# A change to a kernel

A Trainium2 kernel in Tile. Each change is traced through the code before it is run; then its result is given, and at the end why.

## The inputs

From the reference program:

~~~python
D_MODEL = 1024
BATCH = 1
SEQ = 1024
DEPTH = 1
DEC_BATCH = 8
DEC_SEQ = 1
PAST_LEN = 256
PAGE_SIZE = 128
N_HEADS = 16
HEAD_DIM = 64
KV_HEADS = 4
Q_PER_KV = N_HEADS // KV_HEADS
ATTN_SCALE = HEAD_DIM ** -0.5
IDX_HEADS = 8
IDX_DIM = 64
IDX_SCALE = IDX_DIM ** -0.5
IDX_W_SCALE = IDX_HEADS ** -0.5
TOPK_MAX = 256
QBLK = 128
D_SGU = D_MODEL
SGU_GROUPS = 8
SGU_CH = D_SGU // SGU_GROUPS
CHUNK = 128
D_FF = 4 * D_MODEL
PLE_DIM = 256
EPS = 1e-6
IN_SPLITS = (N_HEADS * HEAD_DIM, KV_HEADS * HEAD_DIM, KV_HEADS * HEAD_DIM,
             IDX_HEADS * IDX_DIM, IDX_DIM, IDX_HEADS, D_SGU, D_SGU, D_MODEL, D_MODEL)
IN_WIDTH = sum(IN_SPLITS)
kernel_name = "dsa_gmlp_gated_hybrid_step"
_first_inputs = setup_inputs
_narrow_inputs = setup_inputs
~~~

The reference program's inputs, by name, type and shape:

~~~text
x_prompt: float32 [1, 1024, 1024]
x_sample: float32 [8, 1, 1024]
cache_k: float32 [1, 20, 128, 4, 64]
cache_v: float32 [1, 20, 128, 4, 64]
cache_kidx: float32 [1, 20, 128, 64]
page_table: int32 [8, 2]
p_prompt: float32 [1, 1, 1024, 256]
p_sample: float32 [1, 8, 1, 256]
g_mix: float32 [1, 1024]
w_in: float32 [1, 1024, 6216]
g_q: float32 [1, 64]
g_k: float32 [1, 64]
g_sgu: float32 [1, 1024]
w_s: float32 [1, 8, 128, 128]
b_s: float32 [1, 8, 128]
w_o: float32 [1, 1024, 1024]
g_ffn: float32 [1, 1024]
w_up: float32 [1, 1024, 4096]
w_down: float32 [1, 4096, 1024]
g_ple: float32 [1, 1024]
w_pg: float32 [1, 1024, 1024]
w_p: float32 [1, 256, 1024]
~~~

## The kernel

This version passes the check below. Parts that the changes do not touch are left out, as marked.

~~~python
from contextlib import ExitStack
import concourse.bass as bass
import concourse.tile as tile
from concourse import mybir
from concourse._compat import with_exitstack
from concourse.masks import make_identity
F32 = mybir.dt.float32
F32R = mybir.dt.float32r
I32 = mybir.dt.int32
AF = mybir.ActivationFunctionType
ALU = mybir.AluOpType
PSUM = bass.MemoryType.PSUM
DRAM = bass.MemoryType.DRAM
P = 128
D = 1024
S = 1024
NB = 8
T = S + NB
G = T // 3
KC = D // P
NT = S // P
HQ = 16
HKV = 4
HD = 64
HI = 8
PAST = 256
NPG = 2
LD = PAST + 1
TOPK = 256
TOPK_D = 64
FFB = 8
EPS = 1e-6
NSLOT = 37
BUDGET = {"q": 3000.0, "k": 3000.0, "v": 3000.0, "ga": 3000.0, "vb": 3000.0, "u": 3000.0}
TAKEN = -3.2e38
FUTURE = -3.0e38
BETWEEN = -3.1e38
HIDE = -1e30
GROUPS = [(0, G), (G, 2 * G), (2 * G, 3 * G)]
LATE = [(TOPK, TOPK + (T - TOPK) // 2), (TOPK + (T - TOPK) // 2, T)]
@with_exitstack
def step_kernel(ctx, tc, xT, pT, w_in, w_o, w_up, w_down, w_pg, w_p, gv, gqk, wsT, b_s,
                cache_k, cache_v, cache_ki, pages, yT, kT, kiT, v_nat, vn_nat, vnsT):
    nc = tc.nc
    pe, act, dve, pool, sp = nc.tensor, nc.scalar, nc.vector, nc.gpsimd, nc.sync
    cst = ctx.enter_context(tc.tile_pool(name="cst", bufs=1))
    big = ctx.enter_context(tc.tile_pool(name="slots", bufs=1))
    sml = ctx.enter_context(tc.tile_pool(name="small", bufs=1))
    ps = ctx.enter_context(tc.tile_pool(name="ps", bufs=1, space=PSUM))
    drm = ctx.enter_context(tc.tile_pool(name="drm", bufs=1, space=DRAM))
    ctx.enter_context(tc.manual_schedule())
    def slot(name, shape=(P, T), dt=F32):
        return big.tile(list(shape), dt, name=name, tag="s", bufs=NSLOT)
    def part(name):
        return big.tile([P, G], F32, name=name, tag="part", bufs=3)
    def wide(name, dt=F32):
        return big.tile([P, KC, T], dt, name=name, tag="wide", bufs=1)
    def small(name, shape, dt=F32, bufs=1):
        return sml.tile(list(shape), dt, name=name, tag=name, bufs=bufs)
    def bank(name):
        return ps.tile([P, 512], F32, name=name, tag="mm", bufs=4)
    def bank2(name):
        return ps.tile([P, 1024], F32, name=name, tag="big", bufs=2)
# ... lines 64 to 66 left out
    debt = [0.0]
    def later(n, fn):
        deferred.append([n, fn])
    def pump(ns):
        debt[0] += ns
        while debt[0] > 0 and background:
            try:
                ns = next(background[0])
# ... lines 75 to 84 left out
    def drip():
        if tiny:
            tiny.pop(0)()
    def tick(ns=0.0):
        for gen in list(paced):
            if next(gen, None) is None:
                paced.remove(gen)
        due = []
        for d in deferred:
            d[0] -= 1
            if d[0] <= 0:
                due.append(d)
        for d in due:
            deferred.remove(d)
            d[1]()
        while tiny:
            drip()
        pump(ns)
    def flush():
        while deferred or tiny:
            while tiny:
                drip()
            tick()
# ... lines 108 to 115 left out
    at = [0]
    def load_weight(n):
        if n < len(plan) and n not in raws:
            src, k, _ = plan[n]
            raws[n] = slot("wraw", [P, k, P])
            sp.dma_start(out=raws[n], in_=src)
    def split_weight(n):
        if n < len(plan) and n not in halves:
            load_weight(n)
            _, k, eng = plan[n]
            hi = slot("whi", [P, k, P], F32R)
            lo = slot("wlo", [P, k, P], F32R)
            act.copy(hi, raws[n])
            eng.tensor_tensor(out=lo, in0=raws[n], in1=hi.bitcast(F32), op=ALU.subtract)
            halves[n] = (hi, lo)
    def weight():
        n = at[0]
        at[0] += 1
        split_weight(n)
        if n + 1 != w_in.shape[0]:
            split_weight(n + 1)
        if not n + 1 <= w_in.shape[0] <= n + 2:
            load_weight(n + 2)
        if n + 1 < len(plan) and plan[n + 1][1] < KC:
            split_weight(n + 2)
            load_weight(n + 3)
        return halves.pop(n)
    def dense(A, groups=GROUPS, W=None, base=0):
        hi, lo = W or weight()
        n = len(A[0])
        for a, b in groups:
            p = bank("acc")
            for k in range(n):
                for w, x in ((hi, A[0]), (hi, A[1]), (lo, A[0])):
                    mm(p[:, :b - a], w[:, base + k, :], x[k][:, a:b],
                       start=(k == 0 and w is hi and x is A[0]), stop=(k == n - 1 and w is lo))
            yield a, b, p[:, :b - a]
    def dense_in_step(A, jobs, hook=None):
        n = len(A[0])
        for k in range(n):
            for (hi, lo), groups, outs in jobs:
                for w, x in ((hi, A[0]), (hi, A[1]), (lo, A[0])):
                    for (a, b), p in zip(groups, outs):
                        mm(p[:, :b - a], w[:, k, :], x[k][:, a:b],
                           start=(k == 0 and w is hi and x is A[0]), stop=(k == n - 1 and w is lo))
            if hook:
                hook(k)
        return [[(a, b, p[:, :b - a]) for (a, b), p in zip(groups, outs)] for _, groups, outs in jobs]
    def split_scaled(src, hi, lo, g):
        act.activation(hi, src, AF.Copy, scale=g)
        dve.scalar_tensor_tensor(out=lo, in0=src, scalar=g, in1=hi.bitcast(F32),
                                 op0=ALU.mult, op1=ALU.subtract)
    def inv_rms(sq, n, name, then):
        p = bank2("nst")
        act.activation(p[:, NT:NT + 1], ident[:, 0:1], AF.Copy, scale=0.0)
        def sum_tile(t):
            m = P if t < NT else NB
            mm(p[:m, t:t + 1], sq[:, t * P:t * P + m], ones, start=True, stop=True)
        def power():
            r = small(name, [P, NT + 1])
            dve.tensor_scalar(r, p[:, :NT + 1], 1.0 / n, EPS, op0=ALU.mult, op1=ALU.add)
            pool.tensor_tensor(out=r, in0=r, in1=half[:, :NT + 1], op=ALU.pow)
            then(r, p)
        for t in range(NT + 1):
            tiny.append(lambda t=t: sum_tile(t))
        tiny.append(power)
    def along_tokens(r, q, name):
        R = slot(name)
        p = bank2("rb")
        for t in range(NT):
            pe.transpose(p[:, t * P:(t + 1) * P], r[:, t:t + 1].to_broadcast([P, P]), ident)
        pe.transpose(q[:, 512:512 + NB], r[:NB, NT:NT + 1].to_broadcast([NB, P]), ident[:NB, :NB])
        act.copy(R[:, :S], p)
        act.copy(R[:, S:], q[:, 512:512 + NB])
        return R
    def across(out, col):
        n = col.shape[0]
        mm(out, col.to_broadcast([n, 64]), ident[:n, :n], start=True, stop=True)
# ... lines 194 to 196 left out
    gvt = cst.tile([P, 4, KC], F32, name="gvt")
# ... lines 198 to 203 left out
    gqkt = cst.tile([P, 2], F32, name="gqkt")
    sp.dma_start(out=gqkt, in_=gqk)
    ident = cst.tile([P, P], F32, name="ident")
    make_identity(nc, ident)
    ones = cst.tile([P, 1], F32, name="ones")
    pool.memset(ones, 1.0)
    half = cst.tile([P, 18], F32, name="half")
    pool.memset(half, -0.5)
    pair = cst.tile([P, 2], F32, name="pair")
# ... lines 213 to 234 left out
    X = (xh, xl)
    gq8 = cst.tile([P, 1], F32, name="gq8")
# ... lines 237 to 245 left out
    def index_queries(c, a, b, p):
        q0, q1 = qis[2 * c], qis[2 * c + 1]
        act.copy(q0[0:64, a:b], p[0:64])
        act.copy(q1[64:128, a:b], p[64:128])
        dve.tensor_tensor(out=q0[64:128, a:b], in0=p[0:64], in1=q0[0:64, a:b].bitcast(F32), op=ALU.subtract)
        dve.tensor_tensor(out=q1[0:64, a:b], in0=p[64:128], in1=q1[64:128, a:b].bitcast(F32), op=ALU.subtract)
        if b == T:
            dve.tensor_copy(dqi[:, c, :], p[:, b - a - NB:])
    def input_norm():
        inv_rms(accsq, D, "r_x", lambda r, p: (norm.update(r=r, p=p), later(1, input_norm_along)))
    def input_norm_along():
        norm["R"] = along_tokens(norm["r"], norm["p"], "R_x")
        norm["r2"], norm["r2w"] = small("r2", [P, NT + 1]), small("r2w", [P, NT + 1])
        dve.tensor_tensor(out=norm["r2"], in0=norm["r"], in1=norm["r"], op=ALU.mult)
        dve.tensor_scalar(norm["r2w"], norm["r2"], HI ** -0.5 * HD ** -0.5, None, op0=ALU.mult)
        later(1, index_keys)
        later(2, index_weights)
    def index_keys():
        dve.tensor_tensor(out=kis[0:64, :], in0=kraw[0:64, :], in1=norm["R"][0:64, :], op=ALU.mult)
        sp.dma_start(out=kiT, in_=kis[0:64, :])
        pool.tensor_copy(kid, kis[0:64, S:])
        kih, kil = slot("kih", dt=F32R), slot("kil", dt=F32R)
        key_split.extend([kih, kil])
        act.copy(kih[0:64, :], kis[0:64, :])
        act.copy(kih[64:128, :], kis[0:64, :])
        dve.tensor_tensor(out=kil[0:64, :], in0=kis[0:64, :], in1=kih[0:64, :].bitcast(F32), op=ALU.subtract)
        act.copy(kil[64:128, :], kil[0:64, :].bitcast(F32))
    def index_weights():
        r2w = norm["r2w"]
        p = bank2("wit")
        for t in range(NT):
            pe.transpose(p[:, t * 64:(t + 1) * 64], kraw[64:128, t * P:(t + 1) * P], ident[64:128, 64:128])
        pe.transpose(p[:NB, 512:576], kraw[64:128, S:T], ident[64:128, 64:128])
        dve.tensor_tensor(out=wi[:, :NT, :], in0=p[:, :512].rearrange("p (t c) -> p t c", c=64)[:, :, :HI],
                          in1=r2w[:, :NT].unsqueeze(2).to_broadcast([P, NT, HI]), op=ALU.mult)
        dve.tensor_tensor(out=wi[:NB, NT, :], in0=p[:NB, 512:512 + HI],
                          in1=r2w[:NB, NT:].to_broadcast([NB, HI]), op=ALU.mult)
    at[0] = 2
# ... lines 284 to 288 left out
    for a, b, p in both[1]:
        index_queries(0, a, b, p)
    later(1, input_norm)
    for c in range(1, HI // 2):
        for a, b, p in dense(X, LATE):
# ... lines 294 to 300 left out
    def mask_tile(i):
        L = (i + 1) * P
        if i not in (2, 4):
            return slot("mask", [P, L])
        if not packs:
            packs[0] = slot("mask", [P, 1024])
        return packs[0][:, :L] if i == 2 else packs[0][:, 1024 - L:]
    def score_tiles(tiles):
        behind = None
        n = 0
        for i in tiles:
            L = (i + 1) * P
            mask[i] = m = mask_tile(i)
            for h in range(HI):
# ... lines 315 to 323 left out
                def behind(m=m, rl=rl, h=h, i=i, L=L):
                    if h == 0:
                        dve.tensor_scalar(m, rl, wi[:, i, h:h + 1], None, op0=ALU.mult)
                    else:
                        dve.scalar_tensor_tensor(out=m, in0=rl, scalar=wi[:, i, h:h + 1], in1=m,
                                                 op0=ALU.mult, op1=ALU.add)
                    debt[0] -= 1.1 * L + 60
                    if h == HI - 1:
                        pool.affine_select(out=m[:, L - P:], in_=m[:, L - P:], pattern=[[-1, P]],
                                           compare_op=ALU.is_ge, fill=FUTURE, base=0, channel_multiplier=1)
                        scored.add(i)
                n += 1
                if i > 3 or n % 2 == 0:
                    yield 1
        behind()
        yield 1
    scored = set()
    def take_round(m, rows=P):
        m8 = small("m8", [P, 8], bufs=4)
        dve.max(out=m8[:rows], in_=m)
        return lambda: dve.match_replace(out=m, in_to_replace=m8[:rows], in_values=m, imm_value=TAKEN)
    steps_done = {}
    def left(tiles):
        return TOPK // 4 + 2 - steps_done.get(tiles, 0)
    def take_tiles(tiles):
        while not all(i in scored for i in tiles):
            yield None
        for _ in range(TOPK // 8):
            ns = sum(1.06 * (i + 1) * P + 70 for i in tiles)
            later_ = [take_round(mask[i]) for i in tiles]
            yield ns
            for f in later_:
                f()
            steps_done[tiles] = steps_done.get(tiles, 0) + 2
            yield ns
        for i in tiles:
            dve.tensor_scalar(mask[i], mask[i], BETWEEN, HIDE, op0=ALU.is_gt, op1=ALU.mult)
            done.add(i)
        yield 1500.0
    paced.append(score_tiles(range(2, NT)))
    pairs = [(a, a + 1) for a in range(2, NT, 2)]
    takers = {t: take_tiles(t) for t in pairs}
    background.extend(takers.values())
    msgu_d = drm.tile([P, NT, T], F32, name="msgu_d")
    sga_d = drm.tile([P, NT, T], F32, name="sga_d")
    q_d = drm.tile([P, KC, T], F32, name="q_d")
    ks_d = drm.tile([HKV // 2, P, S], F32, name="ks_d")
    def head_scale(sq, f, then=None):
        env = {}
        def clear():
            env["p"] = bank2("hst")
            act.activation(env["p"][:, 2 * NT:2 * NT + 2], ident[:, 0:2], AF.Copy, scale=0.0)
        def sums():
            for t in range(NT + 1):
                tiny.append(lambda t=t: sum_tile(t))
            tiny.append(factor)
        def sum_tile(t):
            m = P if t < NT else NB
            mm(env["p"][:m, 2 * t:2 * t + 2], sq[:, t * P:t * P + m], pair, start=True, stop=True)
        def factor():
            p = env["p"]
            rb = r2.unsqueeze(2).to_broadcast([P, NT + 1, 2])
            dve.tensor_tensor(out=f, in0=p[:, :2 * NT + 2].rearrange("p (t h) -> p t h", h=2), in1=rb, op=ALU.mult)
            dve.tensor_scalar(f, f, 1.0 / HD, EPS, op0=ALU.mult, op1=ALU.add)
            pool.tensor_tensor(out=f, in0=f, in1=half.rearrange("p (t h) -> p t h", h=2), op=ALU.pow)
        def scale():
            dve.tensor_tensor(out=f, in0=f, in1=r.unsqueeze(2).to_broadcast([P, NT + 1, 2]), op=ALU.mult)
            if then:
                then()
        later(1, clear)
        later(2, sums)
        later(4, scale)
    s_q = small("s_q", [P, HQ // 2, NT + 1, 2])
    dq = small("dq", [P, KC, NB])
    for c in range(KC):
        qc, sq = slot("qc"), slot("sq")
        for a, b, p in dense(X):
            act.copy(qc[:, a:b], p)
            act.activation(sq[:, a:b], p, AF.Square)
            tick(BUDGET["q"])
        sp.dma_start(out=q_d[:, c, :], in_=qc)
        pool.tensor_copy(dq[:, c, :], qc[:, S:])
        head_scale(sq, s_q[:, c])
    dks = [None, None]
    def key_block(c, kr, sq):
        f = small("fk", [P, NT + 1, 2], bufs=2)
        def spread():
            fx = slot("fx", [P, NT, 2, 64])
            dve.tensor_copy(fx, f[:, :NT].unsqueeze(3).to_broadcast([P, NT, 2, 64]))
            def finish():
                pb, pd = bank2("kb"), bank2("kbd")
                for t in range(NT):
                    pe.transpose(pb[:, t * P:(t + 1) * P], fx[:, t].rearrange("p a b -> p (a b)"), ident)
                for h in range(2):
                    across(pd[h * 64:(h + 1) * 64, :NB], f[:NB, NT, h:h + 1])
                ko = slot("ko")
                dve.scalar_tensor_tensor(out=ko[:, :S], in0=kr[:, :S], scalar=gqkt[:, 1:2], in1=pb,
                                         op0=ALU.mult, op1=ALU.mult)
                dve.scalar_tensor_tensor(out=ko[:, S:], in0=kr[:, S:], scalar=gqkt[:, 1:2], in1=pd[:, :NB],
                                         op0=ALU.mult, op1=ALU.mult)
                sp.dma_start(out=kT[c], in_=ko)
                ks = slot("ks")
                act.activation(ks, ko, AF.Copy, scale=gq8)
                dks[c] = small("dks", [P, NB], bufs=2)
                pool.tensor_copy(dks[c], ks[:, S:])
                sp.dma_start(out=ks_d[c], in_=ks[:, :S])
            later(1, finish)
        head_scale(sq, f, spread)
    for c in range(HKV // 2):
        kr, sq = slot("kr"), slot("sq")
        for a, b, p in dense(X):
            act.copy(kr[:, a:b], p)
            act.activation(sq[:, a:b], p, AF.Square)
            tick(BUDGET["k"])
        key_block(c, kr, sq)
    vts = []
    vdec = small("vdec", [NB, HKV * HD])
    def value_block(c, vr):
        p = bank2("vtr")
        for n in range(NT):
            pe.transpose(p[:, n * P:(n + 1) * P], vr[:, n * P:(n + 1) * P], ident)
        vt = slot("vt", [P, NT, P])
        vts.append(vt)
        dve.tensor_tensor(out=vt, in0=p.rearrange("p (n c) -> p n c", c=P),
                          in1=r[:, :NT].unsqueeze(2).to_broadcast([P, NT, P]), op=ALU.mult)
        sp.dma_start(out=v_nat[:S, c * P:(c + 1) * P].rearrange("(n p) c -> p n c", p=P), in_=vt)
        p = bank2("vtd")
        pe.transpose(p[:NB, :P], vr[:, S:], ident)
        dve.tensor_tensor(out=vdec[:, c * P:(c + 1) * P], in0=p[:NB, :P],
                          in1=r[:NB, NT:].to_broadcast([NB, P]), op=ALU.mult)
        if c:
            sp.dma_start(out=v_nat[S:], in_=vdec)
    def project_values():
        for c in range(HKV // 2):
            vr = slot("vr")
            for a, b, p in dense(X):
                act.copy(vr[:, a:b], p)
                tick(BUDGET["v"])
            later(1, lambda c=c, vr=vr: value_block(c, vr))
    od = small("od", [P, KC, NB])
    def decode():
        pt = small("pt", [P, NB * NPG], I32)
        sp.dma_start(out=pt, in_=bass.AP(tensor=pages.tensor, offset=pages.offset, ap=[[0, P], [1, NB * NPG]]))
        io = small("io", [P, 1], I32)
        pool.iota(io, pattern=[[0, 1]], base=0, channel_multiplier=1)
        pf = small("pf", [P, NB * NPG + 1])
        idx = small("idx", [P, NB * NPG], I32)
        def page(out, cache, j):
            pool.indirect_dma_start(out=out, out_offset=None, in_=cache,
                                    in_offset=bass.IndirectOffsetOnAxis(ap=idx[:, j:j + 1], axis=0))
        sel = small("sel", [64, NB, HQ])
        pool.memset(sel, 1.0)
        pool.affine_select(out=sel, in_=sel, pattern=[[-HI, NB], [0, HQ]], compare_op=ALU.is_ge, fill=0.0,
                           base=0, channel_multiplier=1)
        pool.affine_select(out=sel, in_=sel, pattern=[[HI, NB], [0, HQ]], compare_op=ALU.is_ge, fill=0.0,
                           base=HI - 1, channel_multiplier=-1)
        own = small("own", [P, NB])
        pool.memset(own, 1.0)
        pool.affine_select(out=own, in_=own, pattern=[[-HQ, NB]], compare_op=ALU.is_ge, fill=0.0,
                           base=0, channel_multiplier=1)
        pool.affine_select(out=own, in_=own, pattern=[[HQ, NB]], compare_op=ALU.is_ge, fill=0.0,
                           base=HQ - 1, channel_multiplier=-1)
        wd = drm.tile([NB, HI], F32, name="wd")
        sp.dma_start(out=wd, in_=wi[:NB, NT, :])
        wc = small("wc", [NB * HI, 1])
        sp.dma_start(out=wc, in_=wd.rearrange("b (h o) -> (b h) o", o=1))
        yield 1
        yield 1
        dve.tensor_copy(pf[:, :NB * NPG], pt)
        dve.tensor_copy(pf[:, NB * NPG:], io)
        dve.tensor_scalar(idx, pf[:, :NB * NPG], float(P), pf[:, NB * NPG:], op0=ALU.mult, op1=ALU.add)
        kib = slot("kib", [P, NB * NPG, HD])
        zqi = slot("zqi", [64, NB, NB, HI])
        pool.memset(zqi, 0.0)
        for j in range(NB * NPG):
            page(kib[:, j, :], cache_ki, j)
            if j % 2 == 1:
                for h in range(2):
                    b = j // 2
                    pool.tensor_copy(zqi[:, b, b, h::2], dqi[h * 64:(h + 1) * 64, :, b])
                yield 1
        yield 1
        while len(paced) > 1 or deferred:
            yield 1
        p = bank2("dix")
        lg = p[:, :512]
        kbs = {}
        kb2 = slot("kb", [P, 2, 2, LD])
        dw = slot("dw", [P, 4, LD])
        for b in range(NB + 1):
            if b:
                mm(lg[:NB * HI, :LD], zqi[:, b - 1].rearrange("p a c -> p (a c)"), kbs.pop(b - 1),
                   start=(b == 1), stop=(b == NB))
            if b < NB:
                kp = p[:, 512:]
                for g in range(NPG):
                    pe.transpose(kp[:HD, g * P:(g + 1) * P], kib[:, b * NPG + g, :], ident)
                kbs[b] = kb = kb2[:HD, b % 2, 0, :]
                act.copy(kb[:, :PAST], kp[:HD, :PAST])
                act.copy(kb[:, PAST:], kid[:, b:b + 1])
            yield 1
        lr = dw[:NB * HI, 3, :]
        act.activation(lr, lg[:NB * HI, :LD], AF.Relu)
        pool.tensor_scalar(lr, lr, wc, None, op0=ALU.mult)
        yield 1
        mm(p[:, 512:512 + LD], sel.rearrange("p a c -> p (a c)"), lr, start=True, stop=True)
        dm = dw[:, 0, :]
        act.copy(dm, p[:, 512:512 + LD])
        yield 1
        for n in range(TOPK_D // 8):
            take_round(dm)()
            debt[0] -= 800.0
            if n % 4 == 3:
                yield 1
        pool.tensor_scalar(dm, dm, BETWEEN, HIDE, op0=ALU.is_gt, op1=ALU.mult)
        fp = bank2("dqs")
        for h in range(HQ):
            across(fp[(h % 2) * 64:(h % 2) * 64 + 64, (h // 2) * NB:(h // 2 + 1) * NB],
                   s_q[:NB, h // 2, NT, h % 2:h % 2 + 1])
        dve.tensor_tensor(out=dq, in0=dq, in1=fp[:, :KC * NB].rearrange("p (c b) -> p c b", b=NB), op=ALU.mult)
        zqs = [slot("zq", [P, NB, NB * HQ]) for _ in range(2)]
        for z in zqs:
            pool.memset(z, 0.0)
            yield 1
        for kv in range(HKV):
            if kv % 2:
                yield 1
            for h in range(2):
                o = (kv % 2) * 64
                base = zqs[kv // 2][o:o + 64, 0, 4 * kv + h:4 * kv + h + 1]
                dst = bass.AP(tensor=base.tensor, offset=base.offset,
                              ap=[base.ap[0], [2, 2], [NB * HQ + HQ, NB]])
                pool.tensor_copy(dst, dq[h * 64:(h + 1) * 64, 2 * kv:2 * kv + 2, :])
        pgs = {}
        def gather(b, cache):
            pgs[b] = t = slot("pg", [P, 4, HKV * HD])
            for j in range(4):
                page(t[:, j, :], cache, b * NPG + j)
        gather(0, cache_k)
        yield 1
        yield 1
        yield 1
        p = bank2("dsc")
        sd, kp = p[:, :512], p[:, 512:]
        for b in range(NB + 1):
            if b:
                kb = kbs.pop(b - 1)
                for c in range(2):
                    mm(sd[:, :LD], zqs[c][:, b - 1, :], kb[:, c, :], start=(b == 1 and c == 0),
                       stop=(b == NB and c == 1))
            if b < NB:
                if b % 2 == 1 and b + 1 < NB:
                    gather(b + 1, cache_k)
                for g in range(NPG):
                    t = pgs[b - b % 2][:, (b % 2) * 2 + g, :]
                    for c in range(2):
                        pe.transpose(kp[:, c * PAST + g * P:c * PAST + (g + 1) * P], t[:, c * P:(c + 1) * P], ident)
                kbs[b] = kb = kb2[:, b % 2]
                act.activation(kb[:, :, :PAST], kp.rearrange("p (c k) -> p c k", c=2), AF.Copy, scale=gq8)
                for c in range(2):
                    act.copy(kb[:, c, PAST:], dks[c][:, b:b + 1])
            yield 1
        pr = dw[:, 1, :]
        mx = small("dmx", [P, 3])
        dve.tensor_tensor_reduce(out=pr, in0=sd[:, :LD], in1=dm, scale=1.0, scalar=FUTURE, op0=ALU.add,
                                 op1=ALU.max, accum_out=mx[:, 0:1])
        dve.tensor_scalar(mx[:, 1:2], mx[:, 0:1], -1.0, None, op0=ALU.mult)
        act.activation(pr, pr, AF.Exp, bias=mx[:, 1:2], scale=1.0, accum_out=mx[:, 2:3])
        gather(0, cache_v)
        yield 1
        dve.reciprocal(mx[:, 2:3], mx[:, 2:3])
        dve.tensor_scalar(pr, pr, mx[:, 2:3], None, op0=ALU.mult)
        pn = small("pn", [P, NB])
        dve.tensor_scalar(pn, own, pr[:, PAST:], None, op0=ALU.mult)
        yield 1
        yield 1
        p = bank2("dpv")
        po, pp = p[:, :512], p[:, 512:]
        for g in range(NPG):
            pe.transpose(pp[:, g * P:(g + 1) * P], pr[:, g * P:(g + 1) * P], ident)
        pe.transpose(pp[:NB, 2 * P:3 * P], pn, ident)
        ptd = dw[:, 2, :PAST].rearrange("p (g r) -> p g r", g=NPG)
        act.copy(ptd, pp[:, :NPG * P].rearrange("p (g r) -> p g r", g=NPG))
        pnt = small("pnt", [NB, P])
        act.copy(pnt, pp[:NB, 2 * P:3 * P])
        yield 1
        yield 1
        for c in range(2):
            mm(po[:, c * P:(c + 1) * P], vdec[:, c * P:(c + 1) * P], pnt, start=(c == 0), stop=False,
               skip_group_check=True)
        for b in range(NB):
            if b % 2 == 1 and b + 1 < NB:
                gather(b + 1, cache_v)
            for g in range(NPG):
                t = pgs[b - b % 2][:, (b % 2) * 2 + g, :]
                for c in range(2):
                    mm(po[:, c * P + b * HQ:c * P + (b + 1) * HQ], t[:, c * P:(c + 1) * P],
                       ptd[:, g, b * HQ:(b + 1) * HQ], start=False, stop=(g == NPG - 1), skip_group_check=True)
            if b % 2:
                yield 1
        for kv in range(HKV):
            for h in range(2):
                o = (kv % 2) * 64
                base = po[o:o + 64, (kv // 2) * P + 4 * kv + h:(kv // 2) * P + 4 * kv + h + 1]
                src = bass.AP(tensor=base.tensor, offset=base.offset, ap=[base.ap[0], [2, 2], [HQ, NB]])
                dve.tensor_copy(od[h * 64:(h + 1) * 64, 2 * kv:2 * kv + 2, :], src)
    paced.append(decode())
    project_values()
    for g in range(NT):
        sg = slot("sg")
        for a, b, p in dense(X):
            dve.tensor_tensor(out=sg[:, a:b], in0=p, in1=R[:, a:b], op=ALU.mult)
            act.activation(sg[:, a:b], sg[:, a:b], AF.Tanh, scale=0.5)
            tick(BUDGET["ga"])
        pool.tensor_scalar(sg, sg, 0.5, 0.5, op0=ALU.mult, op1=ALU.add)
        sp.dma_start(out=sga_d[:, g, :], in_=sg)
    vacc = slot("vacc")
    vba = wide("vb")
    for g in range(NT):
        vb = vba[:, g, :]
        sq = vacc if g == 0 else slot("sq")
        for a, b, p in dense(X):
            dve.tensor_tensor(out=vb[:, a:b], in0=p, in1=R[:, a:b], op=ALU.mult)
            act.activation(vb[:, a:b], vb[:, a:b], AF.Gelu_apprx_tanh)
            act.activation(sq[:, a:b], vb[:, a:b], AF.Square)
            act.activation(vb[:, a:b], vb[:, a:b], AF.Copy, scale=gvt[:, 1, g:g + 1])
            tick(BUDGET["vb"])
        if g:
            pool.tensor_tensor(out=vacc, in0=vacc, in1=sq, op=ALU.add)
    wst = slot("wst", [P, NT, P])
    sp.dma_start(out=wst, in_=wsT)
    pool.affine_select(out=wst, in_=wst, pattern=[[0, NT], [1, P]], compare_op=ALU.is_ge, fill=0.0,
                       base=0, channel_multiplier=-1)
    bh = slot("bh", [P, NT, P])
    sp.dma_start(out=bh, in_=bass.AP(tensor=b_s.tensor, offset=b_s.offset, ap=[[0, P], [1, NT * P]]))
    pool.tensor_scalar(bh, bh, 0.5, None, op0=ALU.mult)
    w00 = small("w00", [P, NT])
    sp.dma_start(out=w00, in_=bass.AP(tensor=wsT.tensor, offset=wsT.offset, ap=[[0, P], [P, NT]]))
    pool.tensor_scalar(w00, w00, 0.5, None, op0=ALU.mult)
    vnd = small("vnd", [P, NT, NB])
    rvd = small("rvd", [P, NB])
    rv = [None]
    def value_norm():
        inv_rms(vacc, D, "r_v", lambda r, p: (rv.__setitem__(0, r), later(1, lambda: more(p))))
        def more(pd):
            pe.transpose(pd[:, 512:512 + NB], rv[0][:NB, NT:].to_broadcast([NB, P]), ident[:NB, :NB])
            act.copy(rvd, pd[:, 512:512 + NB])
            mix_in(0)
    mixed = {}
    def mix_in(g):
        vg = vba[:, g, :]
        p = bank2("vt")
        for n in range(NT):
            pe.transpose(p[:, n * P:(n + 1) * P], vg[:, n * P:(n + 1) * P], ident)
        vn = slot("vn", [P, NT, P])
        dve.tensor_tensor(out=vn, in0=p.rearrange("p (n c) -> p n c", c=P),
                          in1=rv[0][:, :NT].unsqueeze(2).to_broadcast([P, NT, P]), op=ALU.mult)
        sp.dma_start(out=vn_nat[:, g * P:(g + 1) * P].rearrange("(n p) c -> p n c", p=P), in_=vn)
        dve.tensor_tensor(out=vnd[:, g, :], in0=vg[:, S:], in1=rvd, op=ALU.mult)
        later(2 if g else 1, lambda: mix_out(g, vn))
    def mix_out(g, vn):
        p = bank2("mix")
        for n in range(NT):
            mm(p[:, n * P:(n + 1) * P], vn[:, n, :], wst[:, g, :], start=True, stop=True)
        mixed[g] = mx = slot("mx")
        dve.scalar_tensor_tensor(out=mx[:, :S].rearrange("p (n t) -> p n t", t=P),
                                 in0=p.rearrange("p (n t) -> p n t", t=P), scalar=0.5,
                                 in1=bh[:, g, :].unsqueeze(1).to_broadcast([P, NT, P]),
                                 op0=ALU.mult, op1=ALU.add)
        dve.tensor_scalar(mx[:, S:], vnd[:, g, :], w00[:, g:g + 1], bh[:, g, 0:1], op0=ALU.mult, op1=ALU.add)
    khd, kld = {}, {}
    kss = {}
    def load_keys(c2):
        kss[c2] = slot("ks", [P, S])
        sp.dma_start(out=kss[c2], in_=ks_d[c2])
    def split_keys(c):
        o, x = (c % 2) * 64, 64 - (c % 2) * 64
        ks = kss[c // 2]
        kh, kl = slot("kh", [P, S], F32R), slot("kl", [P, S], F32R)
        act.copy(kh[o:o + 64, :S], ks[o:o + 64, :S])
        act.copy(kh[x:x + 64, :S], ks[o:o + 64, :S])
        dve.tensor_tensor(out=kl[o:o + 64, :S], in0=ks[o:o + 64, :S],
                          in1=kh[o:o + 64, :S].bitcast(F32), op=ALU.subtract)
        act.copy(kl[x:x + 64, :S], kl[o:o + 64, :S].bitcast(F32))
        khd[c], kld[c] = kh, kl
    qts, qsts = {}, {}
    def load_queries(i):
        qts[i] = slot("qt", [P, KC, P])
        sp.dma_start(out=qts[i], in_=q_d[:, :, i * P:(i + 1) * P])
        qsts[i] = [None, None]
    def stack_hi(i, h):
        o = h * 64
        qsts[i][h] = t = slot("qst", [P, KC, P], F32R)
        act.copy(t[o:o + 64], qts[i][o:o + 64])
    def stack_lo(i, h):
        o, x = h * 64, 64 - h * 64
        t = qsts[i][h]
        dve.tensor_tensor(out=t[x:x + 64], in0=qts[i][o:o + 64], in1=t[o:o + 64].bitcast(F32), op=ALU.subtract)
    def stack_first():
        for h in range(2):
            stack_hi(order[0], h)
            stack_lo(order[0], h)
    order = [7, 1, 6, 2, 5, 3, 4, 0]
    us = {}
    def sgu_u(g):
        us[g] = u = slot("u")
        for a, b, p in dense(X):
            dve.tensor_tensor(out=u[:, a:b], in0=p, in1=R[:, a:b], op=ALU.mult)
            act.activation(u[:, a:b], u[:, a:b], AF.Gelu_apprx_tanh)
            tick(BUDGET["u"])
    def sgu_gate(g):
        u, mx = us.pop(g), mixed.pop(g)
        for a, b, p in dense(X):
            sg = part("sg")
            dve.tensor_tensor(out=sg, in0=p, in1=R[:, a:b], op=ALU.mult)
            act.activation(sg, sg, AF.Tanh, scale=0.5)
            dve.scalar_tensor_tensor(out=mx[:, a:b], in0=sg, scalar=1.0, in1=mx[:, a:b],
                                     op0=ALU.add, op1=ALU.mult)
            tick(BUDGET["u"])
        pool.tensor_tensor(out=u, in0=u, in1=mx, op=ALU.mult)
        sp.dma_start(out=msgu_d[:, g, :], in_=u)
    later(2, value_norm)
    sgu_u(0)
    for g in range(NT):
        if g + 1 < NT:
            sgu_u(g + 1)
            later(1, lambda g=g: mix_in(g + 1))
        else:
            load_keys(0)
            load_queries(order[0])
            later(1, lambda: split_keys(0))
            later(2, stack_first)
            later(3, lambda: load_keys(1))
        sgu_gate(g)
    while paced:
        tick()
    sp.dma_start(out=vnsT, in_=vnd)
    flush()
    m = wide("m")
    m01 = slot("m01", [P, 2 * P])
    pool.memset(m01, 0.0)
    pool.affine_select(out=m01[:, P:], in_=m01[:, P:], pattern=[[-1, P]], compare_op=ALU.is_ge, fill=HIDE,
                       base=0, channel_multiplier=1)
    mask[1], mask[0] = m01, m01[:, P:]
    engines = {"PE": pe, "ACT": act, "DVE": dve, "Pool": pool, "SP": sp}
    ops = []
    class Op:
        def __init__(self, eng, ns, fn, deps=(), prio=0.0, lag=0.0):
            self.eng = (eng,) if isinstance(eng, str) else eng
            self.ns = ns if isinstance(ns, tuple) else (ns,)
            self.fn, self.prio, self.lag = fn, prio, lag
            self.deps = [d for d in deps if d is not None]
            self.end = None
            self.on = None
            ops.append(self)
        def start(self, n, free):
            t = free[self.eng[n]]
            for d in self.deps:
                t = max(t, d.end + d.lag + (180.0 if d.on != self.eng[n] else 0.0))
            return t
    def emit():
        free = dict.fromkeys(engines, 0.0)
        todo = list(ops)
        while todo:
            best = None
            for o in todo:
                if any(d.end is None for d in o.deps):
                    continue
                t, e, n = min((o.start(n, free), o.start(n, free) + o.ns[n], n) for n in range(len(o.eng)))
                if len(o.eng) > 1:
                    e, t, n = min((o.start(n, free) + o.ns[n], o.start(n, free), n) for n in range(len(o.eng)))
                key = (t, o.prio)
                if best is None or key < best[0]:
                    best = (key, o, t, e, n)
            _, o, t, e, n = best
            o.end, o.on = e, o.eng[n]
            free[o.on] = e
            o.fn(engines[o.on])
            todo.remove(o)
        return max(free.values())
    keys_ready = {0: None}
    for c in range(1, HKV):
        def ready(_, c=c):
            if c // 2 not in kss:
                load_keys(c // 2)
            split_keys(c)
        keys_ready[c] = Op("ACT", 2800.0, ready, [keys_ready[c - 1]], prio=2 * c - 3.5)
    taken = {}
    prev = None
    for tiles in pairs:
        rounds = [i for i in tiles if i not in done]
        if rounds:
            gen = takers[tiles]
            for _ in range(left(tiles)):
                prev = Op("DVE", sum(1.06 * (i + 1) * P + 70 for i in tiles),
                          lambda e, gen=gen: next(gen, None), [prev], prio=50.0)
            for i in tiles:
                taken[i] = prev
    units = [(order[n + h], c) for n in range(0, NT, 2) for c in range(HKV) for h in range(2)]
    q_ops = {order[0]: []}
    s_ops, s_used, t_ops, t_used, pv_ops, ends, lasts = [], [], [], [], [], [], []
    q_last = {}
    def query_ops(i, deps, prio):
        env = {}
        ld = Op("SP", 60.0, lambda e: load_queries(i), deps, prio, lag=3000.0)
        out = []
        for h in range(2):
            a = Op("ACT", 950.0, lambda e, h=h: stack_hi(i, h), [ld], prio)
            out.append(Op("DVE", 1150.0, lambda e, h=h: stack_lo(i, h), [a], prio))
        q_ops[i] = out
    def unit_ops(n, i, c):
        L = (i + 1) * P
        cols = slice(i * P, (i + 1) * P)
        env = {"p": [], "pt": {}}
        per = 4 if L <= 256 else 2 if L <= 512 else 1
        prio = float(n)
        back2 = ends[n - 2] if n >= 2 else None
        back3 = ends[n - 3] if n >= 3 else None
        room = lasts[n - 3] if n >= 3 else None
        def load(eng):
            env["ga"], env["ms"] = small("ga", [P, 2, P], bufs=3), small("ms", [P, 2, P], bufs=3)
            eng.dma_start(out=env["ga"], in_=sga_d[:, 2 * c:2 * c + 2, cols])
            eng.dma_start(out=env["ms"], in_=msgu_d[:, 2 * c:2 * c + 2, cols])
            env["mx"], env["sum"] = small("mx4", [P, 8], bufs=4), small("sm4", [P, 4], bufs=4)
        ld = Op("SP", 120.0, load, [back3], prio, lag=3000.0)
        def scores(eng, h):
            p = env["sc", h] = bank2("sc")
            lhs = qsts[i][h % 2][:, 2 * c + h // 2, :]
            for a in range(0, L, 512):
                b = min(L, a + 512)
                mm(p[:, a:b], lhs, khd[c][:, a:b], start=True, stop=False)
                mm(p[:, a:b], lhs, kld[c][:, a:b], start=False, stop=True)
        def masked(eng, h):
            if h % per == 0:
                env["room"] = slot("p", [P, per, L])
            s = env["room"][:, h % per, :]
            env["p"].append(s)
            eng.tensor_tensor_reduce(out=s, in0=env["sc", h][:, :L], in1=mask[i], scale=1.0, scalar=FUTURE,
                                     op0=ALU.add, op1=ALU.max, accum_out=env["mx"][:, h:h + 1])
        def bias(eng, h):
            sc = s_q[:, 2 * c + h // 2, i, h % 2:h % 2 + 1]
            eng.scalar_tensor_tensor(out=env["mx"][:, 4 + h:5 + h], in0=env["mx"][:, h:h + 1], scalar=-1.0, in1=sc,
                                     op0=ALU.mult, op1=ALU.mult)
        def exponential(eng, h):
            s = env["p"][h]
            sc = s_q[:, 2 * c + h // 2, i, h % 2:h % 2 + 1]
            eng.activation(s, s, AF.Exp, bias=env["mx"][:, 4 + h:5 + h], scale=sc, accum_out=env["sum"][:, h:h + 1])
        exps = []
        for h in range(4):
            deps = q_ops[i] + [keys_ready[c], room, s_ops[-1] if s_ops else None,
                               s_used[-2] if len(s_used) >= 2 else None]
            so = Op("PE", 0.85 * L + 20, lambda e, h=h: scores(e, h), deps, prio)
            s_ops.append(so)
            mo = Op("DVE", 1.06 * L + 80, lambda e, h=h: masked(e, h), [so, ld, taken.get(i)], prio)
            s_used.append(mo)
            bo = Op("DVE", 130.0, lambda e, h=h: bias(e, h), [mo], prio)
            exps.append(Op("ACT", 1.06 * L + 150, lambda e, h=h: exponential(e, h), [bo], prio))
        def inverse(eng):
            rc = small("rc4", [P, 4], bufs=2)
            eng.reciprocal(rc, env["sum"])
            env["rx"] = small("rx", [P, 4, 64], bufs=1)
            eng.tensor_copy(env["rx"], rc.unsqueeze(2).to_broadcast([P, 4, 64]))
        iv = Op("DVE", 500.0, inverse, exps + [back2], prio + 0.2)
        def along(eng):
            env["po"] = bank("po")
            for a in range(2):
                eng.transpose(env["po"][:, 256 + a * P:256 + (a + 1) * P],
                              env["rx"][:, 2 * a:2 * a + 2].rearrange("p a b -> p (a b)"), ident)
        def gated(eng):
            env["g2"] = small("g2", [P, 2, P], bufs=2)
            eng.tensor_tensor(out=env["g2"], in0=env["po"][:, 256:].rearrange("p (a t) -> p a t", a=2),
                              in1=env["ga"], op=ALU.mult)
        al = Op("PE", 220.0, along, [iv, back2], prio + 0.2)
        gt = Op("DVE", 340.0, gated, [al], prio + 0.2)
        def turn(eng, j):
            env["pp", j] = pp = bank("pp")
            for h in range(4):
                eng.transpose(pp[:, h * P:(h + 1) * P], env["p"][h][:, j * P:(j + 1) * P], ident)
        def keep(eng, j):
            env["pt", j] = pt = big.tile([P, 2, 2, P], F32, name="pt", tag="pt", bufs=3)
            src = env["pp", j].rearrange("p (a b t) -> p a b t", a=2, b=2)
            if eng is act:
                eng.copy(pt, src)
            else:
                eng.tensor_copy(pt, src)
        def values(eng, j):
            pt = env["pt", j]
            for h in range(2):
                mm(env["po"][h * 64:(h + 1) * 64, :256], vts[c // 2][:, j, (c % 2) * HD:(c % 2 + 1) * HD],
                   pt[:, :, h, :], start=(j == 0), stop=(j == i))
        for j in range(i + 1):
            to = Op("PE", 430.0, lambda e, j=j: turn(e, j),
                    exps + [t_ops[-1] if t_ops else None, t_used[-2] if len(t_used) >= 2 else None], prio + 0.1)
            t_ops.append(to)
            ko = Op(("ACT", "DVE"), (500.0, 620.0), lambda e, j=j: keep(e, j),
                    [to, pv_ops[-3] if len(pv_ops) >= 3 else None], prio - 0.5)
            t_used.append(ko)
            pv_ops.append(Op("PE", 460.0, lambda e, j=j: values(e, j),
                             [ko, gt, pv_ops[-1] if pv_ops else None], prio))
        lasts.append(t_ops[-1])
        def merge(eng):
            eng.tensor_tensor(out=env["g2"], in0=env["po"][:, :256].rearrange("p (a t) -> p a t", a=2),
                              in1=env["g2"], op=ALU.mult)
        def add(eng):
            eng.tensor_tensor(out=m[:, 2 * c:2 * c + 2, cols], in0=env["g2"], in1=env["ms"], op=ALU.add)
        mg = Op("DVE", 340.0, merge, [pv_ops[-1]], prio - 0.5)
        ends.append(Op("Pool", 700.0, add, [mg], prio))
    for n, (i, c) in enumerate(units):
        if i not in q_ops:
            query_ops(i, [lasts[n - 4]] if n >= 4 else [], n - 8.0)
        unit_ops(n, i, c)
    emit()
    ga, ms = small("gad", [P, KC, NB]), small("msd", [P, KC, NB])
    sp.dma_start(out=ga, in_=sga_d[:, :, S:])
    sp.dma_start(out=ms, in_=msgu_d[:, :, S:])
    pool.tensor_tensor(out=od, in0=od, in1=ga, op=ALU.mult)
    pool.tensor_tensor(out=m[:, :, S:], in0=od, in1=ms, op=ALU.add)
    W0 = weight()
    mh, ml = [], []
    for k in range(KC):
        h, l = slot("mh", dt=F32R), slot("ml", dt=F32R)
        act.copy(h, m[:, k, :])
# ... lines 946 to 952 left out
    def in_step(A, hook=None, W=None):
        return dense_in_step(A, [(W or weight(), GROUPS, [bank("acc") for _ in GROUPS])], hook)[0]
    class Norm:
        def __init__(self, gi, name):
            self.gi, self.name = gi, name
            self.hi, self.lo = [None] * KC, [None] * KC
            self.acc = slot("acc")
        def square(self, k):
            if k == 0:
                act.activation(self.acc, x1[k], AF.Square)
            else:
                sq = slot("sq")
                act.activation(sq, x1[k], AF.Square)
                eng = dve if k == KC - 1 else pool
                eng.tensor_tensor(out=self.acc, in0=self.acc, in1=sq, op=ALU.add)
        def split(self, k):
            self.hi[k], self.lo[k] = slot("nh", dt=F32R), slot("nl", dt=F32R)
            split_scaled(x1[k], self.hi[k], self.lo[k], gvt[:, self.gi, k:k + 1])
        def keep(self, r, q):
            self.r, self.q = r, q
        def hook(self, k):
            if k == 3:
                inv_rms(self.acc, D, "r_" + self.name, self.keep)
            while tiny:
                drip()
            if k == 6:
                self.R = along_tokens(self.r, self.q, "R_" + self.name)
    M = (mh, ml)
# ... lines 981 to 993 left out
    for f in range(FFB):
# ... lines 995 to 1016 left out
        for o in range(4):
            W = weight()
# ... lines 1019 to 1042 left out
def kernel(x_prompt, x_sample, cache_k, cache_v, cache_kidx, page_table, p_prompt, p_sample, g_mix, w_in,
# ... lines 1044 to 1047 left out
    def lay(a):
        return np.ascontiguousarray(np.asarray(a))
    def chunks(w):
        k, m = w.shape
        return lay(w.reshape(k // P, P, m // P, P).transpose(2, 1, 0, 3))
    def feature_major(a, b):
        a = np.concatenate([np.asarray(a).reshape(S, -1), np.asarray(b).reshape(NB, -1)], 0)
        return lay(a.T.reshape(-1, P, T))
# ... lines 1056 to 1065 left out
    ins = {
# ... lines 1067 to 1075 left out
        "gqk": lay(np.stack([np.tile(np.asarray(g)[0], 2) for g in (g_q, g_k)], 1)),
        "wsT": lay(np.asarray(w_s)[0].transpose(2, 0, 1)),
        "b_s": lay(np.asarray(b_s)[0]),
        "cache_k": lay(np.asarray(cache_k)[0].reshape(-1, HKV * HD)),
        "cache_v": lay(np.asarray(cache_v)[0].reshape(-1, HKV * HD)),
        "cache_ki": lay(np.asarray(cache_kidx)[0].reshape(-1, HD)),
        "pages": lay(np.asarray(page_table).reshape(1, -1)),
# ... lines 1083 to 1088 left out
    args = {n: nc.dram_tensor(n, a.shape, mybir.dt.from_np(a.dtype), kind="ExternalInput").ap()
            for n, a in ins.items()}
    args.update({n: nc.dram_tensor(n, s, F32, kind="ExternalOutput").ap() for n, s in outs.items()})
# ... lines 1092 to 1094 left out
    def token_major(a):
        return np.asarray(a).reshape(-1, T).T
# ... lines 1097 to 1106 left out
~~~

## The check

Each version is built for the chip and then run in the instruction-level simulator with its race detector on. The run must end, and the outputs must be finite and agree with the reference within bounds. A version can fail by a data race, a semaphore race, a deadlock, NaN or inf, wrong values, a read of memory that it has not written, or a refusal by the build. The simulator fills memory that was never written with NaN and refuses most reads of bytes that still belong to an earlier tile. Tile gives a tile its slot at its first write; tiles of one tag take their slots in the order in which the code first writes them, while other ready work may be reordered; a deadlock over slots is found when the kernel is built.

## Change 1, to the kernel above

~~~diff
--- before.py
+++ after.py
@@ -559,9 +559,9 @@
             pgs[b] = t = slot("pg", [P, 4, HKV * HD])
             for j in range(4):
                 page(t[:, j, :], cache, b * NPG + j)
-        gather(0, cache_k)
-        yield 1
-        yield 1
+        for n in range(4):
+            gather(2 * n, cache_k)
+            yield 1
         yield 1
         p = bank2("dsc")
         sd, kp = p[:, :512], p[:, 512:]
@@ -572,8 +572,6 @@
                     mm(sd[:, :LD], zqs[c][:, b - 1, :], kb[:, c, :], start=(b == 1 and c == 0),
                        stop=(b == NB and c == 1))
             if b < NB:
-                if b % 2 == 1 and b + 1 < NB:
-                    gather(b + 1, cache_k)
                 for g in range(NPG):
                     t = pgs[b - b % 2][:, (b % 2) * 2 + g, :]
                     for c in range(2):
@@ -589,8 +587,9 @@
                                  op1=ALU.max, accum_out=mx[:, 0:1])
         dve.tensor_scalar(mx[:, 1:2], mx[:, 0:1], -1.0, None, op0=ALU.mult)
         act.activation(pr, pr, AF.Exp, bias=mx[:, 1:2], scale=1.0, accum_out=mx[:, 2:3])
-        gather(0, cache_v)
-        yield 1
+        for n in range(2):
+            gather(2 * n, cache_v)
+            yield 1
         dve.reciprocal(mx[:, 2:3], mx[:, 2:3])
         dve.tensor_scalar(pr, pr, mx[:, 2:3], None, op0=ALU.mult)
         pn = small("pn", [P, NB])
@@ -612,8 +611,8 @@
             mm(po[:, c * P:(c + 1) * P], vdec[:, c * P:(c + 1) * P], pnt, start=(c == 0), stop=False,
                skip_group_check=True)
         for b in range(NB):
-            if b % 2 == 1 and b + 1 < NB:
-                gather(b + 1, cache_v)
+            if b % 2 == 1 and b + 3 < NB:
+                gather(b + 3, cache_v)
             for g in range(NPG):
                 t = pgs[b - b % 2][:, (b % 2) * 2 + g, :]
                 for c in range(2):
@@ -740,9 +739,11 @@
             dve.scalar_tensor_tensor(out=mx[:, a:b], in0=sg, scalar=1.0, in1=mx[:, a:b],
                                      op0=ALU.add, op1=ALU.mult)
             tick(BUDGET["u"])
+        later(2, lambda: gate_out(g, u, mx))
+    def gate_out(g, u, mx):
         pool.tensor_tensor(out=u, in0=u, in1=mx, op=ALU.mult)
         sp.dma_start(out=msgu_d[:, g, :], in_=u)
-    later(2, value_norm)
+    later(3, value_norm)
     sgu_u(0)
     for g in range(NT):
         if g + 1 < NT:
~~~

### Trace

1. Hunks in order.
   - Score gathers: `gather(0, cache_k)` and two `yield 1` become four gathers (pages 0, 2, 4, 6) with a yield each. Tag "s", `pg` tiles [P,4,256] = 4096 B, below the 4128 B slot.
   - The score loop loses its in-loop `gather(b + 1, cache_k)`.
   - Value gathers: two up front, two yields.
   - The value loop prefetches `b + 3` instead of `b + 1`.
   - `sgu_gate` defers its product and store through `later(2, ... gate_out(g, u, mx))`, so `u` and `mx` (tag "s") live longer.
   - `value_norm` moves from `later(2)` to `later(3)`.

2. Do the page indices stay right? `gather(b, ...)` sets `pgs[b]` and loads idx columns 2b to 2b+3. The score loop reads `pgs[b - b % 2]`, so keys 0, 2, 4, 6, all written before b=0. For values, 0 and 2 come first; b=1 gathers 4, b=3 gathers 6, and b=5 stops because 8 < 8 is false. Reads at b=4 and b=6 find their tiles. `page(...)` is an indirect DMA on GpSimd, where the Trainium skill places indirect DMAs. The values are correct if the tiles can exist.

3. Are the closures right? `g, u, mx` are locals of one `sgu_gate` call, and `gate_out` is bound before the first deferred call. The last `gate_out(7)` runs in `while paced: tick()` or `flush()`, both written before the attention part loads `msgu_d`. The tail drops nothing.

4. Does `mixed[0]` exist in time? Count ticks from the start of `sgu_u(0)`. `value_norm` now fires at tick 3, and its `tiny` work drains in that tick. `more` and `mix_in(0)` run at tick 4, and `mix_out(0)` at tick 5. `sgu_gate(0)` pops `mixed[0]` after tick 6. `mix_in(1)` runs at tick 7 with `rv[0]` set. This closes.

5. How many "s" slots does the new score prefetch need? `NSLOT = 37`. First, the tiles with a later access while decode gathers keys, during the `ga` and `vb` projections:
   - X: `x[k][:, a:b]`, eight chunks for each of xh and xl, 16 tiles, read until `sgu_gate(7)`. Their allocation is partly left out. "wide" holds one tile, taken by `vb` while X lives. Slots (37 × 4128 = 152,736 B) plus wide (33,024 B) make 185,760 B per partition; another 66,048 B would pass the roughly 208 KiB the Trainium skill's SBUF page gives as usable. So X occupies slots.
   - R: 1.
   - Masks 2..7: `mask_tile` packs 2 and 4 together, so 5 tiles, read in attention.
   - `vts`: 2, read by `values`.
   - Weights in the first two groups of a projection: hi, lo for n; hi, lo for n+1; raw for n+2: 5.
   
   That is 16 + 1 + 5 + 2 + 5 = 29. Decode adds `kb2`, `dw` and two `zq`: 33. `kib` and `zqi` are dead after the index loop.

6. Passing code: the `vb` loop with g ≥ 1 adds `vacc` and `sq`, making 35. At odd b, `gather(b + 1)` precedes the reads of the old page tile, so two `pg` live: 37, exactly NSLOT. The count agrees with the constant.

7. Changed code: let the first key gather be in tick A. Tiles 0, 2, 4, 6 are first written in ticks A, A+1, A+2, A+3. The remaining `yield 1` takes A+4. b=0 runs at A+5, b=1 at A+6. `pgs[0]` has its last reader at b=1, so nothing of the four is released before A+6. From A+3 all four live: 33 + 4 = 37, with no slot yet for the projection's own tile. During `ga` there is also `sg`: 38. During `vb` with g=0 there is `vacc`: 38; with g ≥ 1, `vacc` and `sq`: 39, and three pages already give 38.

8. Where does this fall? Score tiles yield about 41 times from the start of `q` (24 + 6 + 6 ticks for q, k, v), so `dix` starts near tick 43. Nine index trips, then about 8 yields, put A near tick 60, and `ga` ends at 60. The window lies in the `ga`/`vb` region on either side of a few ticks' error. After a third group the current weight's hi and lo are dead, giving 2 back, but the next `weight()` call writes hi, lo and a raw again. Ticks A+2 to A+5 contain one projection start.

9. Could other engines run ahead and free a slot? Say a projection tile or a weight half lacks a slot. Its first write is on VectorE (`sg`, `vb`'s companion work) or ScalarE (`act.copy(hi, raws[n])`, `act.activation(sq...)`). The release wanted is `pg` 0, after the b=1 transposes into `kp`. Those overwrite `kp` and must follow `act.activation(kb[:, :, :PAST], kp...)` of b=0, a ScalarE instruction written later than the blocked one. The Trainium skill calls the ScalarE and VectorE queues strict FIFO, and `tc.manual_schedule()` keeps the written order. If instead a gather is what lacks a slot, b=0 and b=1 follow it for pages 0, but GpSimd stalls before the `vacc` add that frees `sq`, and the next `sq` or weight half is again ahead of the needed ScalarE copy. The waits form a cycle.

10. Value side: `kb2` and `zqs` are dead by then. Pages peak at 3 at b=1, so 29 + `dw` + `vacc` + `sq` + 3 = 35, within 37.

11. Deferred gate: at the first tick of `sgu_u(g+2)`, 29 + `wst` + `bh` + u(g), mx(g), u(g+1), u(g+2), mx(g+1) = 36. In `sgu_gate(7)`, `gate_out(6)` was queued before `stack_first` and runs first, so the two new `qst` tiles find room. This fits, barely.

12. Weighing: indices, closures and later stages hold. The four key page tiles live together raise the demand on tag "s" from exactly 37 to 38 or 39, and the release needed lies behind the blocked write in order. No wrong value or race is met earlier. The forecast is a slot deadlock found at build; the remaining doubt is the unseen X allocation and the exact tick phase.

Verdict before the run: it deadlocks (chance of passing: 9 in 100).

### Result

The version deadlocked.

~~~text
DeadlockException: Deadlock detected!
Tile wlo_3617 (needed by I-3619, InstTensorTensor from kernel.py::129) is waiting for a slot of tag 's' of pool 'slots' (bufs=37); all of that tag's slots are held by R_x_402, dw_2712, kb_2711, mask_1374, mask_1778, mask_2206, mask_611, mask_779, pg_3409, pg_3455, pg_3513, pg_3561, vacc_3476, vt_2299, vt_2483, whi_3478, whi_3616, wlo_3479, wraw_3482, xh_115, xh_124, xh_131, xh_138, xh_145, xh_152, xh_159, xh_166, xl_116, xl_125, xl_132, xl_139, xl_146, xl_153, xl_160, xl_167, zq_3258, zq_3259.
If the tiles on a line above must be live at the same time, raise bufs= for their tag or give some of them another tag.
  line 1093, in kernel: with tile.TileContext(nc) as tc:
~~~

## Trying a fix

Step 7 found this: the four printed holders named `pg`, with both `zq`, `dw_2712`, `kb_2711` and `vacc_3476`, already fill bufs=37 while `wlo_3617` is still unwritten. A repair must cap live key pages at two.

~~~diff
--- before.py
+++ after.py
@@ -560,5 +560,5 @@
             for j in range(4):
                 page(t[:, j, :], cache, b * NPG + j)
-        for n in range(4):
+        for n in range(2):
             gather(2 * n, cache_k)
             yield 1
@@ -577,4 +577,6 @@
                     for c in range(2):
                         pe.transpose(kp[:, c * PAST + g * P:c * PAST + (g + 1) * P], t[:, c * P:(c + 1) * P], ident)
+                if b % 2 == 1 and b + 3 < NB:
+                    gather(b + 3, cache_k)
                 kbs[b] = kb = kb2[:, b % 2]
                 act.activation(kb[:, :, :PAST], kp.rearrange("p (c k) -> p c k", c=2), AF.Copy, scale=gq8)
~~~

Tiles 0 and 2 come first; 4 and 6 are gathered only after the transposes that last read 0 and 2. Two key pages live give 29 + 4 + 2, and `vacc` with `sq` makes 37, exactly NSLOT, with every needed release written earlier. The new risk is that two pages now stay live through most of the loop with no slot spare. The deferred gate, hidden until now, recounts to 36. Left-out allocations are the remaining doubt. Chance of passing: 86 in 100.

The patched version passed the check.

The pass confirms that the failing demand on tag "s" is gone, though the patched version was not run on a chip. The patch cures the fault but gives up gathering pages 4 and 6 before the score loop. The tiles that the cause lists do not "already fill bufs=37": they are 9, and 28 others hold the rest. "must cap live key pages at two" is too strict: by the tick count b=1 falls in `vb` with g=0, where the count is 33 + `vacc` + 3 = 37, so page 4 could also be gathered before those transposes. At b=3, in g=1, `sq` makes the same order 38, and page 6 would then wait for the transposes written just after it, which do not wait for it. The other hunks were not tested alone.

## Why change 1 failed

The rule is the check's own statement: tiles of one tag are first written in the order in which the code writes them. A first write that finds the tag full therefore needs a release that does not itself wait for that write. Here page 0 is released only after the transposes of b=1, which wait for the ScalarE copy into `kb` of b=0. That copy stands in ScalarE's order behind the first write of `sq` in `vb` with g=1, and `sq` can take a slot only after `wlo_3617` has one. Before the change, `gather(b + 1, cache_k)` inside the loop protected these lines, because it never held more than two key pages.

On a chip. The build stops while the instructions are being ordered, so no program exists and nothing reaches a chip.

The trace in hindsight. Steps 5, 7 and 9 decided it and hold in what the case needs. Step 9 puts the blocked first write on VectorE or ScalarE, which is unsupported for a `lo`: its engine is the `eng` of `plan`, which is left out. The cycle does not depend on that engine, because the first write of `sq`, which is on ScalarE, comes after that of the `lo` in the tag's order.

The 16 X tiles, inferred in step 5 from a byte total, are confirmed by the holders' names. The tick estimate of step 8 rested partly on `score_tiles`, also partly left out; the ids put A at the second-last `ga` tick, 59, against "near tick 60". The value prefetch and deferred `gate_out` of steps 10 and 11 stand unchanged in the patched version.

To carry over. When a change prefetches more tiles of a shared tag, add up every live tile of that tag at the next first write, and check whether the release it needs has to wait, through an engine's order or the tag's, for that blocked write.
